# A change to a kernel

A Trainium2 kernel in raw Bass. Each change is traced through the code before it is run; then its result is given, and at the end why.

## The inputs

From the reference program:

~~~python
D_MODEL = 1024
BATCH = 1
SEQ = 512
DEPTH = 1
GRID_W = 64
CTX_LEN = 256
HEAD_DIM = 64
ATTN_HEADS = 8
ATTN_KV_HEADS = 2
GQA_GROUP = ATTN_HEADS // ATTN_KV_HEADS
RET_HEADS = 8
ATTN_WIDTH = ATTN_HEADS * HEAD_DIM
KV_WIDTH = ATTN_KV_HEADS * HEAD_DIM
RET_WIDTH = RET_HEADS * HEAD_DIM
MIX_WIDTH = ATTN_WIDTH + RET_WIDTH
IN_PROJ_WIDTH = ATTN_WIDTH + 2 * KV_WIDTH + 4 * RET_WIDTH
SPLITS = (ATTN_WIDTH, ATTN_WIDTH + KV_WIDTH, ATTN_WIDTH + 2 * KV_WIDTH,
          ATTN_WIDTH + 2 * KV_WIDTH + RET_WIDTH, ATTN_WIDTH + 2 * KV_WIDTH + 2 * RET_WIDTH,
          ATTN_WIDTH + 2 * KV_WIDTH + 3 * RET_WIDTH)
FFN_HIDDEN = -(-8 * D_MODEL // (3 * 256)) * 256
N_MOD = 6
QBLOCK = 128
RET_CHUNK = 128
ROPE_BASE = 10000.0
ATTN_SCALE = HEAD_DIM ** -0.5
EPS = 1e-6
N_MIXERS = 2
N_HY_LAYERS = (DEPTH + N_MIXERS - 1) // N_MIXERS
N_ML_LAYERS = DEPTH // N_MIXERS
SHORT_W = 3
HY_EMB_BANDS = 16
HY_EMB_DIM = 1 + 2 * HY_EMB_BANDS
HY_FILTER_WIDTH = 64
ML_HEADS = 4
def setup_inputs(seed=0):
    out = dict(first_inputs(seed))
    for name, value in second_inputs(seed + 1).items():
        if name != "x":
            out[name + "_2"] = value
    return out
def setup_inputs(seed=0):
    import zlib
    import numpy as np
    out = dict(_drawn_inputs(seed))
    spreads = {}
    factors = {'g_post_mix': 3.685,
     'g_pre_ffn': 2.929,
     'g_post_ffn': 3.753,
     'q_norm_g': 8.0,
     'k_norm_g': 8.0,
     'mod_b_2': 3.708,
     'norm_g_2': 8.0,
     'final_g_2': 19.845,
     'hy_b_in_2': 8.0,
     'hy_sc_b_2': 8.0,
     'hy_f_b1_2': 8.0,
     'hy_f_b2_2': 8.0,
     'hy_f_b3_2': 7.363,
     'hy_freq_2': 8.0,
     'hy_b_out_2': 200.0,
     'ffn_conv_b_2': 58.98}
    for name, (base, spread) in spreads.items():
        noise = np.random.default_rng([zlib.crc32(name.encode()), seed]).standard_normal(out[name].shape)
        drawn = base * np.exp(spread * noise) if base else spread * noise
        out[name] = jnp.asarray(drawn.astype(out[name].dtype))
    for name, factor in factors.items():
        out[name] = (out[name] * factor).astype(out[name].dtype)
    return out
~~~

## The kernel

This version passes the check below. Parts that the changes do not touch are left out, as marked.

~~~python
from contextlib import ExitStack
import numpy as np
import concourse.bass as bass
from concourse import mybir
F32 = mybir.dt.float32
F32R = mybir.dt.float32r
ALU = mybir.AluOpType
ACT = mybir.ActivationFunctionType
P = 128
D = 1024
KT = D // P
L = 512
# ... lines 13 to 24 left out
HYF = 64
# ... lines 26 to 33 left out
COLS = [("g_pre_mix", KT), ("g_post_mix", KT), ("g_pre_ffn", KT), ("g_post_ffn", KT),
# ... lines 35 to 74 left out
class Own:
    def __init__(self, eng, sem):
        self.eng, self.sem, self.n, self.i, self.per = eng, sem, 0, None, 0
# ... lines 78 to 82 left out
        self.base, self.i, self.per = self.n, i, per
    def repeat(self, i):
        self.n, self.i = self.base, i
    def leave(self, times):
# ... lines 87 to 93 stand in the diff
        BASE = (nc.sbuf_base + 63) // 64 * 64
        K = 1024
        COLB = 4096
        colt = sb("colt", 0, [P, NCOL])
# ... lines 98 to 105 left out
        ident = sb("ident", o_mat + 1536, [P, P])
# ... lines 107 to 112 left out
        o_t = o_ws + 4 * U2 * 4
        o_h = o_t + 20 * K
        H = sb("H", o_h, [P, 2, KT, L], F32R)
        Y = sb("Y", o_h, [P, KT, L])
        o_r = o_h + 32 * K
        assert BASE + o_r + 102 * K <= nc.sbuf_usable_end, (BASE + o_r + 102 * K, nc.sbuf_usable_end)
        sqb = sb("sqb", o_t, [P, 2, L])
        rstd = sb("rstd", o_t + 4 * K, [P, L])
        rstdc = sb("rstdc", o_t + 16 * K, [P, LC])
        accc = sb("accc", o_t + 17 * K, [P, LC])
        tb = sb("tb", o_t + 6 * K, [P, 4, L])
        acc = sb("acc", o_t + 14 * K, [P, L])
        rtmp = sb("rtmp", o_t + 18 * K, [P, L])
# ... lines 126 to 138 left out
        KR = sb("KR", o_r + 38 * K, [P, NPAIR, LA])
# ... lines 140 to 142 left out
        VT = sb("VT", o_t, [P, 2, LA])
        RU = sb("RU", o_t + 6 * K, [P, 2, LA])
# ... lines 145 to 147 left out
        RM = sb("RM", o_t + 18 * K, [P, L])
# ... lines 149 to 158 left out
        KD = [[sb("KD00", o_t, [P, 512]), sb("KD01", o_t + 2 * K, [P, 512])],
              [sb("KD10", o_t + 4 * K, [P, 512]), sb("KD11", o_t + 16 * K, [P, 512])]]
        QFB = sb("QFB", o_t, [P, 2, 2, L])
        pr = sb("pr", o_t + 8 * K, [P, 2, L])
        Dm = sb("Dm", o_t + 12 * K, [P, 8, P])
        gsq = sb("gsq", o_t + 16 * K, [P, 2, L])
        PA = sb("PA", o_r + 38 * K, [P, 6, L])
        PB = sb("PB", o_t, [P, 6, L])
        mfirst = [sb(f"mfirst{i}", o_h + 4 * K * i, [P, U1]) for i in range(8)] + \
                 [sb(f"mfirst{i}", o_r + 24 * K + 4 * K * (i - 8), [P, U1]) for i in range(8, 12)]
        mring = [sb("mring0", o_t + 8 * K, [P, D]), sb("mring1", o_t + 16 * K, [P, D]), sb("mring2", o_r + 96 * K, [P, D])]
        mwin = [sb("mwin0", o_r + 50 * K, [P, D]), sb("mwin1", o_r + 54 * K, [P, D])]
        sink_w = sb("sink_w", o_r + 81 * K, [P, D], mybir.dt.bfloat16)
        Ym = sb("Ym", o_r, [P, KT, L])
        hid = sb("hid", o_r, [P, 2, FT, L], F32R)
# ... lines 174 to 185 stand in the diff
        HM = sb("HM", o_r, [P, 4, D])
        fwo = sb("fwo", o_r + 88 * K, [P, 2, D])
        fdif = sb("fdif", o_r + 96 * K, [P, D])
        absum = sb("absum", o_r + 96 * K, [P, D])
        fz = sb("fz", o_r + 100 * K, [P, 2, P])
        cb_ = sb("cb_", o_t, [P, 2, L + 2])
        ca = sb("ca", o_t + 5 * K, [P, 2, L])
        zN = sb("zN", o_r, [P, 4, 512])
        zs = sb("zs", o_r + 88 * K, [P, 4, 512])
# ... lines 195 to 200 stand in the diff
        centre = sb("centre", o_r + 74 * K, [P, P])
        upw = sb("upw", o_r + 80 * K, [P, 2, 2, U1], F32R)
        PS = stack.enter_context(nc.psum_tensor("PS", [P, 8, 512], F32))
# ... lines 204 to 207 left out
        def sem(name):
            return stack.enter_context(nc.semaphore(name))
# ... lines 210 to 212 left out
        s_x = sem("s_x")
        s_xc = sem("s_xc")
        s_rope = sem("s_rope")
# ... lines 216 to 222 stand in the diff
        s_out = sem("s_out")
        wload = [sem(f"wload{i}") for i in range(RAW)]
        w_hi = sem("w_hi")
# ... lines 226 to 267 left out
        y_b, y_c, y_z, z_tr, z_n, z_f, z_e, z_b, z_y = (
            sem("y_b"), sem("y_c"), sem("y_z"), sem("z_tr"), sem("z_n"), sem("z_f"), sem("z_e"), sem("z_b"),
# ... lines 270 to 274 left out
        k_abs, k_sum, k_inv = sem("k_abs"), sem("k_sum"), sem("k_inv")
# ... lines 276 to 304 left out
        def spectrum(c, f, part):
            return KS[:, c, (1, 0, 2, 3)[2 * f + part // 2], part % 2, :]
# ... lines 307 to 357 left out
        def _(sp):
            def load(name, i, dst_slot, src):
                sp.dma_start(wraw[:, dst_slot, 0:WIDTH[name]], src).then_inc(wload[dst_slot], 16)
# ... lines 361 to 380 left out
            sp.dma_start(colt[:, :], cols).then_inc(s_cols, 16)
            for v in range(2):
                sp.dma_start(crow_t[:, v, :], crow[:, 2 * v]).then_inc(s_crow, 16)
            def load_first(x):
                if x < RAW:
                    load("mod_a", x, x, w["mod_a"][x])
                else:
                    sp.dma_start(mfirst[x - RAW][:, :], mod_x[x - RAW]).then_inc(mfirst_on[x - RAW], 16)
            sp.dma_start(ones[:, :], mats[0]).then_inc(s_small, 16)
            for x in range(6):
                load_first(x)
            for k0 in (0, KT // 2):
                sp.dma_start(X[:, k0:k0 + KT // 2, :], xT[:, k0:k0 + KT // 2]).then_inc(s_x, 16)
            for x in range(6, 13):
                load_first(x)
            sp.dma_start(Xc[:, :, :], ctxT).then_inc(s_xc, 16)
            for x in range(13, 16):
                load_first(x)
            for j, m in ((1, bones), (2, swap), (3, ident)):
                sp.dma_start(m[:, :], mats[j]).then_inc(s_small, 16)
            def load_beside(k):
                if k >= 2:
                    sp.wait_ge(m_rd, k - 1)
                sp.dma_start(mwin[k % 2][:, :], mod_w[k]).then_inc(mw_on[k % 2], 16)
            for i in range(22):
# ... lines 406 to 410 left out
                if i == 1:
                    sp.dma_start(posb[:, :], posT).then_inc(s_feat, 16)
                    sp.dma_start(fwb[:, :, :], fw).then_inc(s_feat, 16)
                if i == 2:
                    sp.dma_start(ropet[:, :, :], rope).then_inc(s_rope, 16)
                if i == 6:
                    sp.wait_ge(n_h, 2 * KT)
                    sp.dma_start(rd[:, :, :], rdist).then_inc(s_rd, 16)
# ... lines 419 to 421 left out
            sp.dma_start(crow_t[:, 1, :], crow[:, 1]).then_inc(s_crow, 16)
            for i in range(8):
                load_static("w_out", i)
            def load_mod(k):
                sp.wait_ge(m_rd, MOD_B + k - MRING + 1)
                sp.dma_start(mring[k % MRING][:, :], mod_c[k]).then_inc(mload[k % MRING], 16)
            for x in range(2 * FT + 16):
                if x < 2 * FT:
                    load_static("ffn_in", x)
                else:
                    load_static("ffn_out", x - 2 * FT)
                    if x == 2 * FT + 7:
                        sp.wait_ge(w_done, ORD["ffn_out"])
                        sp.dma_start(dect[:, 0, :, :], decay[0]).then_inc(s_dec[0], 16)
                    elif x == 2 * FT + 9:
                        sp.wait_ge(m_rd, MOD_B + MOD_C)
                        sp.dma_start(fwo[0:HYF, :, :], fwout[0]).then_inc(s_hyc, 16)
                        sp.dma_start(fwo[HYF:P, :, :], fwout[1]).then_inc(s_hyc, 16)
                    elif x == 2 * FT + 11:
                        sp.dma_start(dect[:, 1, :, :], decay[1]).then_inc(s_dec[1], 16)
# ... lines 442 to 444 left out
                    for k in ffn_mods(x - MOD_LEAD):
                        load_mod(k)
            for i in range(RAW):
# ... lines 448 to 454 stand in the diff
            for i in range(8):
                load_static("hy_out", i)
            load_loop("up", 0, 2 * FT // RAW)
# ... lines 458 to 470 left out
        def split_hi(act, name, i, r=None, after=None):
# ... lines 472 to 478 left out
            nc.scalar.activation(split_parts(name, i, r)[0], wraw[:, g % RAW, 0:n], ACT.Copy).then_inc(w_hi, 1)
        def split_lo(dve, name, i, r=None):
# ... lines 481 to 484 left out
            nc.vector.tensor_tensor(part_lo, wraw[:, g % RAW, 0:n], part_hi.bitcast(F32), ALU.subtract).then_inc(w_lo, 1)
# ... lines 486 to 510 left out
        def _(pe):
# ... lines 512 to 572 left out
            def aux(n):
                if n < NV:
# ... lines 575 to 579 left out
                    for t in range(LA // P):
                        dst = PS[:, 6 + t // 4, (t % 4) * P:(t % 4 + 1) * P]
                        if n == 0:
                            tr = nc.tensor.transpose(dst, VT[:, n % 2, t * P:(t + 1) * P], ident[:, :])
                        else:
                            tr = nc.tensor.matmul(dst, VT[:, n % 2, t * P:(t + 1) * P], centre[:, :], start=True,
                                                  stop=True)
                    tr.then_inc(v_tr, 1)
# ... lines 588 to 601 left out
            def key_transposes(i):
# ... lines 603 to 608 left out
                for t in range(NPAIR):
                    tr = nc.tensor.transpose(PS[:, 2, t * P:(t + 1) * P], KR[:, t, j * P:(j + 1) * P],
                                             ident[:, :])
                tr.then_inc(k_tr, 1)
# ... lines 613 to 873 left out
                with pe.Fori(1, 3) as i:
                    four(i, False)
                four(3, False, True)
# ... lines 877 to 889 stand in the diff
            BANK_FREE = ((0, 0, 0, 0, 1, 2, 3, 4), (5, 6, 7, 9, 0, 0, 0, 0))
            def filter_spectrum(c, outs):
                for o in outs:
# ... lines 893 to 896 left out
                    for i, (table, plane, r) in enumerate(terms):
                        mm = nc.tensor.matmul(PS[:, spectrum_bank(c, o), :], fw4[:, table, :],
# ... lines 899 to 910 left out
            filter_tile(7)
            filter_spectrum(1, range(2))
            pe.wait_ge(k_e, 8)
# ... lines 914 to 920 stand in the diff
                for j in range(KT):
                    mm = nc.tensor.matmul(PS[:, 7, j:j + 1], absum[:, j * P:(j + 1) * P], ones[:, 0:1],
                                          start=True, stop=True)
# ... lines 924 to 934 left out
            def z_transposes(c):
                if c:
                    pe.wait_ge(z_n, 4)
                    pe.wait_ge(z_b, 2)
                else:
                    pe.wait_ge(k_e, 16)
# ... lines 941 to 960 stand in the diff
                    filter_sums()
# ... lines 962 to 991 stand in the diff
                for par in range(2):
                    for n in range(4):
                        a, f = 2 * par + n // 2, n % 2
                        mm = nc.tensor.matmul(PS[:, inverse_bank(j), par * 256:(par + 1) * 256],
# ... lines 996 to 1011 left out
        def _(act):
# ... lines 1013 to 1026 left out
            def square(q, src, n=L):
                if q >= 2:
                    act.wait_ge(n_acc, acc_base(q // KT) + q % KT - 1)
                SC.activation(sqb[:, q % 2, 0:n], src, ACT.Square).then_inc(n_sq, 1)
# ... lines 1031 to 1089 left out
            for n in range(22):
# ... lines 1091 to 1097 left out
                if n < NV:
                    if n >= 2:
                        act.wait_ge(v_tr, n - 1)
                    own(SC.activation(VT[:, n % 2, 0:L], lat, ACT.Copy))
                    SC.activation(VT[:, n % 2, L:LA], ctx, ACT.Copy).then_inc(q_ev, 1)
# ... lines 1103 to 1109 left out
                if normed_head(n):
                    g = col("k_g") if n == NV else col("q_g")
                    own(SC.activation(SQ[:, 0:L], lat, ACT.Square))
                    if n == NV:
                        own(SC.activation(SQ[:, L:LA], ctx, ACT.Square))
                        own(SC.activation(RU[:, n % 2, L:LA], ctx, ACT.Copy, scale=g))
                    SC.activation(RU[:, n % 2, 0:L], lat, ACT.Copy, scale=g).then_inc(q_ev, 1)
                elif n < NG:
                    own(SC.activation(KR[:, n - 6, L:LA], ctx, ACT.Copy, scale=HD**-0.5))
                    SC.activation(RU[:, n % 2, 0:L], lat, ACT.Copy, scale=HD**-0.5).then_inc(q_ev, 1)
                elif n < NQA:
                    SC.activation(G[:, n - NG, :], lat, ACT.Silu).then_inc(q_ev, 1)
                else:
                    SC.activation(RU[:, n % 2, 0:L], lat, ACT.Copy).then_inc(q_ev, 1)
# ... lines 1124 to 1134 left out
                elif n in (18, 19):
# ... lines 1136 to 1138 left out
                    SC.activation(Kst[own_rows, e, :], KA[own_rows, :], ACT.Copy).then_inc(a_kh, 1)
                elif n == 20:
                    for e in range(2):
                        own_rows, _ = head_rows(e)
                        SC.activation(K2[own_rows, e, :], KA[own_rows, :], ACT.Copy).then_inc(a_kh, 1)
            def query_high(t):
# ... lines 1145 to 1150 left out
                for e in range(2):
                    own_rows, _ = head_rows(e)
                    SC.activation(q_high(t, e)[own_rows, :], QA[own_rows, t, :], ACT.Copy).then_inc(a_qh, 1)
            def ret_out(t):
# ... lines 1155 to 1158 left out
                SC.activation(QR[:, t, :], out_bank(t), ACT.Copy).then_inc(r_o, 1)
# ... lines 1160 to 1165 left out
            def gn_high(t):
                act.wait_ge(g_val, t + 1)
                SC.activation(H[:, 0, 4 + t, :], G[:, t, :], ACT.Copy).then_inc(g_hi, 1)
            def shift_high(h):
# ... lines 1170 to 1172 left out
                SC.activation(q_low(t, e)[other, :], PS[other, 4, :], ACT.Copy).then_inc(a_mh, 1)
# ... lines 1174 to 1187 left out
            def att_high(t):
                act.wait_ge(a_o, 2 * (t + 1))
                SC.activation(H[:, 0, t, :], R[:, t % 2, :], ACT.Copy).then_inc(a_h, 1)
# ... lines 1191 to 1235 left out
            for n in range(8):
# ... lines 1237 to 1240 left out
                SC.activation(Ym[:, n, :], PS[:, n % 2, :], ACT.Copy).then_inc(n_y, 1)
# ... lines 1242 to 1253 left out
            def ffn_four(i, first, last):
                for u in range(4):
# ... lines 1256 to 1265 left out
                    else:
                        act.wait_ge(h_val, i * 2 + (j + 1))
                        SC.activation(hid[:, 0, i * 2 + j, :], hv[:, j, :], ACT.Copy).then_inc(h_hi, 1)
# ... lines 1269 to 1272 left out
            def down_four(i, last):
                for u in range(4):
# ... lines 1275 to 1278 left out
                    if u % 2:
                        act.wait_ge(n_acc, i * 2 + (acc_base(4) + j - 1))
                        SC.activation(sqb[:, j, :], PS[:, j, :], ACT.Square).then_inc(n_sq, 1)
                        SC.activation(Y[:, i * 2 + j, :], PS[:, j, :], ACT.Copy).then_inc(n_y, 1)
# ... lines 1283 to 1294 left out
            def spectrum_out(c, outs):
                for o in outs:
                    act.wait_ge(k_f, 8 * c + o + 1)
                    SC.activation(KS[:, c, o // 2, o % 2, :], PS[:, spectrum_bank(c, o), :], ACT.Copy).then_inc(k_e, 1)
# ... lines 1299 to 1335 left out
            def z_tokens(c):
                if c:
                    act.wait_ge(z_f, 8)
# ... lines 1339 to 1350 stand in the diff
                    absolute(1)
                elif n == 8:
                    act.wait_ge(k_max, 2)
# ... lines 1354 to 1368 stand in the diff
                SC.activation(H[:, 0, j, :], yv[:, j % 2, :], ACT.Copy).then_inc(i_hi, 1)
            for j in range(KT):
                act.wait_ge(i_mm, j + 1)
                if j >= 2:
                    act.wait_ge(i_val, j - 1)
                SC.activation(yt[:, j % 2, :].rearrange("p (m r) -> p r m", r=2),
                              PS[:, inverse_bank(j), :].rearrange("p (r m) -> p r m", r=2), ACT.Copy,
# ... lines 1376 to 1444 left out
            def up_high(i, j):
                act.wait_ge(h_val, i * 2 + (FT + j + 1))
                SC.activation(hid[:, 0, i * 2 + j, :], hv[:, j % 2, :], ACT.Copy).then_inc(h_hi, 1)
            def up_four(i, first, last):
                for u in range(4):
                    act.wait_ge(w_done, i * 4 + (ORD["up"] + u + 1))
                    j = u // 2
                    if u % 2 == 0:
                        SC.activation(der("taps", 9 * j, 9), colt[:, bass.ds(i * 18 + (COL["conv_w"] + 9 * j), 9)],
                                      ACT.Copy).then_inc(h_tp, 1)
                        SC.activation(cva[:, j, :, :].rearrange("p a b -> p (a b)"), PS[:, u, :], ACT.Copy,
# ... lines 1456 to 1492 left out
        def _(pool):
            own = Own(pool, s_pool)
            PL = nc.gpsimd
            def sums(k, n=L, kts=range(KT)):
                for kt in kts:
# ... lines 1498 to 1505 left out
                    else:
                        pool.wait_ge(n_acc, acc_base(k) + kt)
                        PL.tensor_tensor(acc_of(k), acc_of(k), sqb[:, q % 2, 0:n], ALU.add).then_inc(n_acc, 1)
            def abs_sum(c):
# ... lines 1510 to 1512 left out
                own(PL.tensor_tensor(absum[:, cs], HP[:, 0, cs], HP[:, 1, cs], ALU.add))
                own(PL.tensor_tensor(absum[:, cs], absum[:, cs], HP[:, 2, cs], ALU.add))
                PL.tensor_tensor(absum[:, cs], absum[:, cs], HP[:, 3, cs], ALU.add).then_inc(k_sum, 1)
# ... lines 1516 to 1532 left out
            for h in range(8):
                PL.tensor_scalar(Dm[:, h, :], rd[:, 0, :], der("lg_f", h), None, ALU.mult)
                own(PL.tensor_scalar(dtmp[:, :], rd[:, 1, :], der("lg_b", h), None, ALU.mult))
                ins = PL.tensor_tensor(Dm[:, h, :], Dm[:, h, :], dtmp[:, :], ALU.add)
# ... lines 1537 to 1542 left out
            PL.tensor_tensor(Dm[:, :, :], Dm[:, :, :], ident[:, :].unsqueeze(1).to_broadcast([P, 8, P]),
                             ALU.add).then_inc(r_dm, 1)
# ... lines 1545 to 1568 left out
        def _(dve):
            own = Own(dve, s_dve)
            VE = nc.vector
            def stt(o, a, s, b, op0=ALU.mult, op1=ALU.add):
                return VE.scalar_tensor_tensor(out=o, in0=a, scalar=s, in1=b, op0=op0, op1=op1)
            def scaled(k, src, gain, kts, n=L):
                for kt in kts:
                    if kt == 0:
                        dve.wait_ge(n_rs, k + 1)
                    if kt < KT:
                        wait_buffer(dve, k * KT + kt)
                        stt(tb[:, kt % 4, 0:n], src[:, kt, 0:n], der(gain, kt), root_of(k), ALU.mult,
                            ALU.mult).then_inc(n_t, 1)
            def low(k, c, kt, h, shift, n=L):
                dve.wait_ge(n_hi, c + 1)
                stt(h[:, 1, kt, :], tb[:, kt % 4, 0:n], shift, h[:, 0, kt, :].bitcast(F32), ALU.add,
                    ALU.subtract).then_inc(n_h, 1)
# ... lines 1586 to 1598 left out
            def residual(k, kt):
                wait_tile(dve, k, kt)
                VE.tensor_tensor(X[:, kt, :], X[:, kt, :], tb[:, kt % 4, :], ALU.add).then_inc(n_x, 1)
            def residuals(k, src, gain, kts=range(KT)):
                for kt in kts:
                    wait_tile(dve, k, kt)
                    VE.tensor_tensor(X[:, kt, :], X[:, kt, :], tb[:, kt % 4, :], ALU.add).then_inc(n_x, 1)
# ... lines 1606 to 1660 left out
            VE.tensor_tensor(der("mod", 0, 2 * MOD_ON_PE), PS[:, 7, 0:2 * MOD_ON_PE], col("b_mod", 0, 2 * MOD_ON_PE),
                             ALU.add).then_inc(m_cols, 1)
# ... lines 1663 to 1705 left out
            def key_low(e):
                rows, other = head_rows(e)
                dve.wait_ge(a_kh, e + 1)
                VE.tensor_tensor(Kst[other, e, :], KA[rows, :], Kst[rows, e, :].bitcast(F32),
                                 ALU.subtract).then_inc(a_kl, 1)
# ... lines 1711 to 1742 left out
            for n in range(23):
# ... lines 1744 to 1757 left out
                elif m >= 0 and roped(m):
# ... lines 1759 to 1771 left out
                    if not normed_q:
                        VE.tensor_tensor(dst, dst, RM[:, :], ALU.add).then_inc(q_done, 1)
# ... lines 1774 to 1801 left out
            def query_low(t, *only):
                for e in only or range(2):
# ... lines 1804 to 1806 left out
                    VE.tensor_tensor(q_low(t, e)[rows, :], QA[rows, t, :], q_high(t, e)[rows, :].bitcast(F32),
                                     ALU.subtract).then_inc(a_ql, 1)
# ... lines 1809 to 1823 left out
            def shift_low(h):
# ... lines 1825 to 1828 left out
                VE.tensor_tensor(q_low(t, e)[rows, :], PS[rows, 4, :], q_low(t, e)[rows, :].bitcast(F32),
                                 ALU.subtract).then_inc(a_ml, 1)
# ... lines 1831 to 1835 left out
            def att_low(t):
                dve.wait_ge(a_h, t + 1)
                VE.tensor_tensor(H[:, 1, t, :], R[:, t % 2, :], H[:, 0, t, :].bitcast(F32),
                                 ALU.subtract).then_inc(a_lo, 1)
# ... lines 1840 to 1846 left out
            def gn_low(t):
                dve.wait_ge(g_hi, t + 1)
                VE.tensor_tensor(H[:, 1, 4 + t, :], G[:, t, :], H[:, 0, 4 + t, :].bitcast(F32),
                                 ALU.subtract).then_inc(g_h, 1)
# ... lines 1851 to 1920 left out
            stt(der("a_ffn", 0, KT), mod_pair(4, 0), 1.0, col("g_pre_ffn", 0, KT), ALU.add,
# ... lines 1922 to 1928 left out
            def ffn_four(i, first, last):
                for u in range(4):
# ... lines 1931 to 1937 left out
                    if u % 2:
# ... lines 1939 to 1944 left out
                        VE.tensor_tensor(hid[:, 1, i * 2 + j, :], hv[:, j, :], hid[:, 0, i * 2 + j, :].bitcast(F32),
                                         ALU.subtract).then_inc(h_lo, 1)
# ... lines 1947 to 1950 left out
            def filter_weights():
                dve.wait_ge(s_hyc, 32)
                own(VE.tensor_tensor(fdif[HYF:P, :], fwo[0:HYF, 0, :], fwo[0:HYF, 1, :], ALU.subtract))
                own(VE.tensor_tensor(fwo[0:HYF, 0, :], fwo[0:HYF, 0, :], fwo[0:HYF, 1, :], ALU.add))
# ... lines 1955 to 1971 left out
            own(stt(der("a_hy", 0, KT), der("mod2", KT, KT), 1.0, col("g_hy", 0, KT), ALU.add, ALU.mult))
            own(VE.tensor_tensor(der("p_hy", 0, KT), der("mod2", 2 * KT, KT), col("hy_b_out", 0, KT), ALU.mult))
            stt(der("a_ffn2", 0, KT), der("mod2", 4 * KT, KT), 1.0, col("g_ffn2", 0, KT), ALU.add,
# ... lines 1975 to 1987 left out
            own(VE.tensor_tensor(der("mx", 0, 3 * KT), der("mx", 0, 3 * KT), col("hy_sc_b", 0, 3 * KT), ALU.add))
            def lows_5(kts):
                lows(5, 3 * KT, H, lambda kt: mod2_col(0, kt), X, "a_hy", kts)
            def filter_spectra(c, step):
                s, t = KS[:, c, :, :, :], kT[c]
                if step == 0:
                    dve.wait_ge(k_e, 8 * (c + 1))
                    own(VE.tensor_tensor(t[:, :, :], s[:, 0, :, :], s[:, 1, :, :], ALU.subtract))
                    own(VE.tensor_tensor(s[:, 0, :, :], s[:, 0, :, :], s[:, 1, :, :], ALU.add))
                elif step == 1:
                    own(VE.tensor_tensor(s[:, 1, :, :], s[:, 0, :, :], s[:, 2, :, :], ALU.add))
                    own(VE.tensor_tensor(s[:, 0, :, :], s[:, 0, :, :], s[:, 2, :, :], ALU.subtract))
                else:
                    own(VE.tensor_tensor(s[:, 2, :, :], t[:, :, :], s[:, 3, :, :], ALU.add))
                    VE.tensor_tensor(s[:, 3, :, :], t[:, :, :], s[:, 3, :, :], ALU.subtract).then_inc(k_k, 1)
# ... lines 2003 to 2006 left out
            def add_squares(kts):
                for kt in kts:
# ... lines 2009 to 2013 left out
                    else:
                        dve.wait_ge(n_acc, acc_base(5) + kt)
                        VE.tensor_tensor(acc[:, :], acc[:, :], sqb[:, q % 2, :], ALU.add).then_inc(n_acc, 1)
# ... lines 2017 to 2035 left out
            def hy_unit(n):
# ... lines 2037 to 2039 left out
                part = ca[:, n % 2, :]
                own(stt(part, cb_[:, n % 2, 0:L], col("hy_sc_w", 3 * n), part))
                stt(part if n < 16 else X0[:, n - 16, :], cb_[:, n % 2, 2:L + 2], col("hy_sc_w", 3 * n + 2),
                    part).then_inc(y_c, 1)
# ... lines 2044 to 2057 stand in the diff
                k_re, k_im = spectrum(k // 2, f, 2 * d), spectrum(k // 2, f, 2 * d + 1)
                re, im = zp[2 * d][:, :], zp[2 * d + 1][:, :]
                VE.tensor_tensor(re, z_re, k_re, ALU.mult)
                own(VE.tensor_tensor(im, z_im, k_im, ALU.mult))
                VE.tensor_tensor(re, re, im, ALU.subtract)
                VE.tensor_tensor(z_re, z_re, k_im, ALU.mult)
                own(VE.tensor_tensor(z_im, z_im, k_re, ALU.mult))
                own(VE.tensor_tensor(z_re, z_re, z_im, ALU.add))
            def z_final(k):
                to = [spectrum(k // 2, k % 2, part) for part in range(4)]
                VE.tensor_tensor(to[0], zp[0][:, :], zp[2][:, :], ALU.add)
                VE.tensor_tensor(to[2], zp[0][:, :], zp[2][:, :], ALU.subtract)
                VE.tensor_tensor(to[1], zs[:, 0, :], zs[:, 2, :], ALU.add)
                VE.tensor_tensor(to[3], zs[:, 0, :], zs[:, 2, :], ALU.subtract).then_inc(z_y, 1)
                dve.wait_ge(z_y, k + 1)
            STEPS = {0: (0, 0), 2: (0, 1), 4: (1, 0), 5: (0, 2), 6: (1, 1), 7: (1, 2)}
            for n in range(24):
# ... lines 2075 to 2078 left out
                    magnitudes(0)
                elif n == 3:
                    magnitudes(1)
                elif n == 8:
# ... lines 2083 to 2097 stand in the diff
                    z_products(1, 1)
# ... lines 2099 to 2113 stand in the diff
            z_final(3)
            split_lo(dve, "hy_out", 0)
            def inv_low(j):
                dve.wait_ge(i_hi, j + 1)
                VE.tensor_tensor(H[:, 1, j, :], yv[:, j % 2, :], H[:, 0, j, :].bitcast(F32),
                                 ALU.subtract).then_inc(i_h, 1)
            for j in range(KT):
                dve.wait_ge(i_ev, j + 1)
                own(stt(yt[:, j % 2, :], Z[:, j, :], col("hy_bias", j), yt[:, j % 2, :]))
# ... lines 2123 to 2129 left out
            for n in range(6):
                split_lo(dve, "hy_out", n + 2)
                dve.wait_ge(o_ev, n + 1)
                VE.tensor_tensor(X[:, n, :], X[:, n, :], hyt[:, n % 2, :], ALU.add).then_inc(n_x, 1)
            split_lo(dve, "up", 0)
            def half_residual(n, half):
                cs = half_of(half * KT)
                dve.wait_ge(o_ev, n + 1 + 2 * half)
                VE.tensor_tensor(X[:, n, cs], X[:, n, cs], hyt[:, n % 2, cs],
                                 ALU.add).then_inc(t_x if half == 0 else n_x, 1)
# ... lines 2140 to 2147 left out
            def half_low(i):
                dve.wait_ge(n_hi, 4 * KT + i + 1)
                stt(H[:, 1, i % KT, half_of(i)], tb[:, i % 4, 0:HL], mod2_col(3, i % KT),
                    H[:, 0, i % KT, half_of(i)].bitcast(F32), ALU.add, ALU.subtract).then_inc(n_h, 1)
# ... lines 2152 to 2170 left out
            def up_low(i, j):
                dve.wait_ge(h_hi, i * 2 + (FT + j + 1))
                VE.tensor_tensor(hid[:, 1, i * 2 + j, :], hv[:, j % 2, :], hid[:, 0, i * 2 + j, :].bitcast(F32),
                                 ALU.subtract).then_inc(h_lo, 1)
# ... lines 2175 to 2224 left out
def tables():
    f32 = np.float32
    m = np.zeros((4, P, P), f32)
# ... lines 2228 to 2233 left out
    inv_freq = (f32(10000.0) ** (-np.arange(n_freq, dtype=f32) / f32(n_freq))).astype(f32)
    tok = np.arange(L)
    ang = np.concatenate([(tok // GRID_W).astype(f32)[:, None] * inv_freq, (tok % GRID_W).astype(f32)[:, None] * inv_freq],
                         axis=1).T
    ang = np.tile(ang, (4, 1))
    sign = np.where(i % HD < HALF, -1.0, 1.0).astype(f32)[:, None]
    rope = np.stack([np.cos(ang), np.sin(ang) * sign], 1).astype(f32)
    d = (i[None, :] - i[:, None]).astype(f32)
    rdist = np.stack([np.maximum(d, 0), np.maximum(-d, 0), np.broadcast_to(i[None, :] + 1, (P, P)),
                      np.broadcast_to(P - i[None, :], (P, P))], 1).astype(f32)
    t = np.linspace(0.0, 1.0, L, dtype=f32)[:, None]
    w = (f32(TWO_PI) * np.arange(L, dtype=f32)[:, None] / f32(L)).astype(f32)
    bands = np.linspace(1e-4, BANDS - 1, BANDS, dtype=f32)[None, :]
    pos = np.ascontiguousarray(np.concatenate([t, np.cos(bands * w), -np.sin(bands * w)], 1).T.astype(f32))
    deltas = np.linspace(np.log(1e-2) / 1.5, np.log(1e-2) / 0.3, D, dtype=f32)
    dec = np.exp(-t * np.abs(deltas)).astype(f32)
    tokens = [np.arange(L)[r::4] for r in range(4)]
    decay = np.stack([dec[x] for x in tokens]).reshape(4, P, 2, D // 2).transpose(2, 1, 0, 3)
    decay = np.ascontiguousarray(decay)
# ... lines 2253 to 2268 stand in the diff
    k, n = w_.shape
    u = w_.reshape(k // P, P, n // P, P).transpose(2, 1, 0, 3)
    if order is not None:
        u = u[order]
    return np.ascontiguousarray(u.reshape(len(u), P, k))
def rows_of(w_):
    return np.ascontiguousarray(w_.T.reshape(-1, P, w_.shape[0]))
def half_units(w_):
    u = units(w_)
    return np.ascontiguousarray(u.reshape(-1, P, 2, U2).transpose(0, 2, 1, 3).reshape(-1, P, U2))
def kernel(**a):
# ... lines 2280 to 2297 left out
    weights = dict(
# ... lines 2299 to 2302 left out
    def rep(v):
        return np.broadcast_to(v.reshape(1, -1), (P, v.size))
    def two(v):
        return np.concatenate([v, v]).reshape(P, 1)
    sc_w = a["hy_sc_w_2"][0].reshape(3, 3 * KT, P)[:, hy_order]
    parts = dict(
# ... lines 2309 to 2312 left out
        hy_b_in=columns(a["hy_b_in_2"][0])[:, hy_order], hy_sc_w=sc_w.transpose(2, 1, 0).reshape(P, -1),
        hy_sc_b=columns(a["hy_sc_b_2"][0])[:, hy_order], hy_bias=columns(a["hy_bias_2"][0]),
        hy_b_out=columns(a["hy_b_out_2"][0]),
        conv_w=a["ffn_conv_w_2"][0].reshape(9, FT, P).transpose(2, 1, 0).reshape(P, -1),
        conv_b=columns(a["ffn_conv_b_2"][0]), q_g=two(a["q_norm_g"][0]), k_g=two(a["k_norm_g"][0]),
        dec_f=rep(a["ret_decay_fwd"][0]), dec_b=rep(a["ret_decay_bwd"][0]),
        dec_p=np.concatenate([np.repeat(a["ret_decay_" + n][0].reshape(NPAIR, 2), HD, 1).T for n in ("fwd", "bwd")], 1),
        key_pos=np.stack([P - 1 - np.arange(P), 2 * P - 1 - np.arange(P), np.arange(P), P + np.arange(P)], 1),
        sel=(np.arange(P) % 32 == 0).reshape(P, 1), freq=two(a["hy_freq_2"][0]),
        fb1=two(a["hy_f_b1_2"][0]), fb2=two(a["hy_f_b2_2"][0]), fb3=two(a["hy_f_b3_2"][0]),
        eps=np.full((P, 1), EPS, np.float32),
        c=np.stack([columns(a["c"][0]), columns(a["c_ctx"]), columns(a["c_2"][0])], 2).reshape(P, -1))
    cols = np.concatenate([parts[name] for name, _ in COLS], 1).astype(np.float32)
    fw = np.zeros((HYF, 3, HYF), np.float32)
    fw[0:2 * BANDS + 1, 0] = a["hy_f_w1_2"][0]
    fw[:, 1] = a["hy_f_w2_2"][0]
    fw[:, 2] = a["hy_f_w3_2"][0]
    def tiles(x):
        return np.ascontiguousarray(x[0].T.reshape(KT, P, -1).transpose(1, 0, 2))
    f_out = a["hy_f_wout_2"][0].reshape(HYF, 2, D)
    arrays = dict(xT=tiles(a["x"]), ctxT=tiles(a["ctx"]), cols=cols, fw=fw, mod_x=first[RAW:], mod_w=rows[:MOD_W], mod_c=rows[MOD_B:],
                  crow=np.stack([rep(a["c"][0]), rep(a["c_2"][0]), rep(a["c_ctx"])], 1), fwout=np.stack([f_out, np.repeat(f_out[:, 1:], 2, 1)]), **tables())
# ... lines 2335 to 2342 left out
    build(nc, w=waps, out=out, **aps)
    r = run_bass_kernel_spmd(nc, [arrays], core_ids=[0])
    y = np.asarray(r.results[0]["out"])
    return np.ascontiguousarray(y.transpose(1, 0, 2).reshape(D, L).T)[None]
~~~

## The check

Each version is built for the chip and then run in the instruction-level simulator with its race detector on. The run must end, and the outputs must be finite and agree with the reference within bounds. A version can fail by a data race, a semaphore race, a deadlock, NaN or inf, wrong values, a read of memory that it has not written, or a refusal by the build. The simulator fills memory that was never written with NaN and refuses most reads of bytes that still belong to an earlier tile.

## Change 1, to the kernel above

~~~diff
--- before.py
+++ after.py
@@ -87,7 +87,7 @@
         assert self.n - self.base == self.per, (self.n - self.base, self.per)
         self.n = self.base + times * self.per
         self.i = None
-def build(nc, xT, ctxT, cols, mats, w, rope, rdist, crow, mod_x, mod_w, mod_c, posT, fw, fwout, decay, fwd, fwd4, inv, out):
+def build(nc, xT, ctxT, cols, mats, w, rope, rdist, crow, mod_x, mod_w, mod_c, posT, fw, fwout, decay, fwd4, inv, out):
     def sb(name, at, shape, dt=F32):
         return nc.alloc_sbuf_tensor_at(name, shape, dt, offset=BASE + at)
     with ExitStack() as stack:
@@ -174,12 +174,11 @@
         sl = sb("sl", o_t, [P, 2, L])
         hv = sb("hv", o_t + 4 * K, [P, 2, L])
         cva = sb("cva", o_t + 14 * K, [P, 2, ROWS, GRID_W])
-        fwdt = sb("fwdt", o_r + 80 * K, [P, 4, 2, 256])
         invt = sb("invt", o_r + 8 * K, [P, 4, 2, 256])
         dect = sb("dect", o_h + 16 * K, [P, 2, 4, 512])
         KS = sb("KS", o_r + 16 * K, [P, 2, 4, 2, 512])
         kT = [sb("kT0", o_r + 88 * K, [P, 2, 512]), sb("kT1", o_r, [P, 2, 512])]
-        fw4 = sb("fw4", o_r + 64 * K, [P, 10, P])
+        fw4 = sb("fw4", o_r + 80 * K, [P, 10, P])
         Z = sb("Z", o_r + 64 * K, [P, KT, L])
         X0 = sb("X0", o_r + 48 * K, [P, KT, L])
         HP = sb("HP", o_r + 48 * K, [P, 4, D])
@@ -195,6 +194,9 @@
         zp = [sb("zp0", o_r + 96 * K, [P, 512]), sb("zp1", o_r + 98 * K, [P, 512]),
               sb("zp2", o_t + 11 * K, [P, 512]), sb("zp3", o_t + 13 * K, [P, 512])]
         zE = sb("zE", o_t + 15 * K, [P, 2, 512])
+        zF = [sb("zF0", o_r + 48 * K, [P, 2, 512]), sb("zF1", o_r + 72 * K, [P, 2, 512])]
+        zA = [sb("zA0", o_r + 52 * K, [P, 2, 512]), sb("zA1", o_r + 76 * K, [P, 2, 512])]
+        zB = sb("zB", o_r + 64 * K, [P, 4, 512])
         yt = sb("yt", o_t, [P, 2, L])
         yv = sb("yv", o_t + 4 * K, [P, 2, L])
         hyt = sb("hyt", o_t + 16 * K, [P, 2, L])
@@ -216,7 +218,6 @@
         s_rd = sem("s_rd")
         s_crow = sem("s_crow")
         s_hyc = sem("s_hyc")
-        s_fwd = sem("s_fwd")
         s_fw4 = sem("s_fw4")
         s_dec = [sem("s_dec0"), sem("s_dec1")]
         s_inv = sem("s_inv")
@@ -448,7 +449,6 @@
                 load_static("hy_in", i)
             sp.wait_ge(w_done, ORD["hy_in"])
             sp.dma_start(fw4[:, :, :], fwd4).then_inc(s_fw4, 16)
-            sp.dma_start(fwdt[:, :, :, :], fwd).then_inc(s_fwd, 16)
             load_loop("hy_in", RAW, 5)
             sp.wait_ge(k_sum, 2)
             sp.dma_start(invt[:, :, :, :], inv).then_inc(s_inv, 16)
@@ -877,13 +877,6 @@
             pairs("ffn_in", 2 * KT, h_sl, 0, h_val, 0)
             down("ffn_out", 0, n_y, KT)
             total(4)
-            def spectrum_part(a, cos_src, sin_src, c, f, b0):
-                src = cos_src if a % 2 == 0 else sin_src
-                for mt in range(2):
-                    mm = nc.tensor.matmul(PS[:, b0 + a, :], fwdt[:, a, mt, f * P:(f + 1) * P],
-                                          src[:, (a // 2) * 2 + mt, c * 512:(c + 1) * 512], start=mt == 0,
-                                          stop=mt == 1)
-                return mm
             SPECTRUM_TERMS = (((0, 0, 0),), ((1, 1, 0),), ((4, 0, 2),), ((5, 1, 2),),
                               ((2, 0, 1), (6, 0, 3)), ((3, 1, 1), (7, 1, 3)),
                               ((3, 0, 1), (8, 0, 3)), ((9, 1, 1), (6, 1, 3)))
@@ -914,7 +907,6 @@
             total_first(5, (4, 5))
             total_squares(5, (6, 7))
             filter_spectrum(1, range(2, 8))
-            pe.wait_ge(s_fwd, 16)
             def filter_sums():
                 pe.wait_ge(k_sum, 2)
                 pe.wait_ge(k_e, 16)
@@ -941,20 +933,22 @@
                 for j in range(4):
                     pe.wait_ge(y_z, 4 * c + j + 1)
                     for g in range(4):
-                        par, mt = g // 2, g % 2
-                        tr = nc.tensor.transpose(PS[:, 2 + g, j * P:(j + 1) * P],
-                                                 Z[:, 4 * c + j, mt * 256 + par:(mt + 1) * 256:2], ident[:, :])
+                        tr = nc.tensor.transpose(PS[:, 2 + g, j * P:(j + 1) * P], Z[:, 4 * c + j, g:L:4], ident[:, :])
                         if j == 3:
                             tr.then_inc(z_tr, 1)
-            def z_spectrum(k, parts):
-                for a in parts:
-                    if a == 0:
-                        pe.wait_ge(z_n, 4 * (k // 2 + 1))
-                        if k:
-                            pe.wait_ge(z_b, k)
-                        else:
-                            pe.wait_ge(k_inv, 1)
-                    spectrum_part(a, zN, zN, 0, k % 2, 4).then_inc(z_f, 1)
+            def z_spectrum(c, r):
+                if r == 0:
+                    pe.wait_ge(z_n, 4 * (c + 1))
+                elif r == 1:
+                    if c == 0:
+                        pe.wait_ge(k_inv, 1)
+                    else:
+                        pe.wait_ge(z_e, 4)
+                elif r == 3:
+                    pe.wait_ge(z_e, 4 * c + 2)
+                for part in range(2):
+                    nc.tensor.matmul(PS[:, (2, 6, 4, 2)[r] + part, :], fw4[:, 2 * r + part, :], zN[:, r, :], start=True,
+                                     stop=True).then_inc(z_f, 1)
             for n in range(24):
                 hy_unit(n)
                 if n == 7:
@@ -962,30 +956,24 @@
                 elif n == 8:
                     z_transposes(0)
                 elif n == 9:
-                    z_spectrum(0, (0, 1))
+                    z_spectrum(0, 0)
+                    z_spectrum(0, 1)
                 elif n == 10:
-                    z_spectrum(0, (2, 3))
-                elif n == 12:
-                    z_spectrum(1, (0, 1))
-                elif n == 13:
-                    z_spectrum(1, (2, 3))
+                    z_spectrum(0, 2)
+                    z_spectrum(0, 3)
                 elif n == 16:
                     z_transposes(1)
                 elif n == 17:
-                    z_spectrum(2, (0, 1))
+                    z_spectrum(1, 0)
+                    z_spectrum(1, 1)
                 elif n == 18:
-                    z_spectrum(2, (2, 3))
-                elif n == 20:
-                    z_spectrum(3, (0, 1))
-                elif n == 21:
-                    z_spectrum(3, (2, 3))
+                    z_spectrum(1, 2)
+                    z_spectrum(1, 3)
             pe.wait_ge(s_inv, 16)
             for j in range(KT):
                 if j % 4 == 0:
                     pe.wait_ge(z_y, j // 2 + 2)
                     if j == 0:
-                        pe.wait_ge(z_n, 8)
-                    else:
                         pe.wait_ge(z_b, 4)
                 elif j == 2:
                     pe.wait_ge(y_b, 24)
@@ -1339,12 +1327,15 @@
                 for g in range(4 * c, 4 * c + 4):
                     act.wait_ge(z_tr, g + 1)
                     SC.activation(zN[:, g % 4, :], PS[:, 2 + g % 4, :], ACT.Copy).then_inc(z_n, 1)
-            def z_even(k):
-                if k:
-                    act.wait_ge(z_b, k)
-                for a in range(2):
-                    act.wait_ge(z_f, 4 * k + a + 1)
-                    SC.activation(zE[:, a, :], PS[:, 4 + a, :], ACT.Copy).then_inc(z_e, 1)
+            def z_copies(c):
+                if c:
+                    act.wait_ge(z_b, 2)
+                else:
+                    act.wait_ge(k_sum, 2)
+                for r in range(2):
+                    for part in range(2):
+                        act.wait_ge(z_f, 8 * c + 2 * r + part + 1)
+                        SC.activation((zE, zF[c])[r][:, part, :], PS[:, (2, 6)[r] + part, :], ACT.Copy).then_inc(z_e, 1)
             for n in range(24):
                 hy_unit(n)
                 if n == 1:
@@ -1354,15 +1345,11 @@
                     act.wait_ge(k_k, 2)
                     z_tokens(0)
                 elif n == 9:
-                    z_even(0)
-                elif n == 12:
-                    z_even(1)
+                    z_copies(0)
                 elif n == 16:
                     z_tokens(1)
                 elif n == 17:
-                    z_even(2)
-                elif n == 20:
-                    z_even(3)
+                    z_copies(1)
             act.wait_ge(y_c, 25)
             def inv_high(j):
                 act.wait_ge(i_val, j + 1)
@@ -2044,14 +2031,26 @@
                 if n < 16 and n % 2:
                     dve.wait_ge(y_c, n + 2)
                     VE.tensor_tensor(Z[:, n // 2, :], ca[:, 0, :], ca[:, 1, :], ALU.mult).then_inc(y_z, 1)
-            def z_sums(k):
-                dve.wait_ge(z_e, 2 * (k + 1))
-                dve.wait_ge(z_f, 4 * (k + 1))
-                for part in range(2):
-                    VE.tensor_tensor(zs[:, part, :], zE[:, part, :], PS[:, 6 + part, :], ALU.add)
-                VE.tensor_tensor(zs[:, 2, :], zE[:, 0, :], PS[:, 6, :], ALU.subtract)
-                VE.tensor_tensor(zs[:, 3, :], zE[:, 1, :], PS[:, 7, :], ALU.subtract).then_inc(z_b, 1)
-                dve.wait_ge(z_b, k + 1)
+            def z_fold_even(c):
+                dve.wait_ge(z_e, 4 * c + 2)
+                dve.wait_ge(z_f, 8 * c + 6)
+                VE.tensor_tensor(zB[:, 0:2, :], zE[:, :, :], PS[:, 4:6, :], ALU.subtract)
+                VE.tensor_tensor(zs[:, 0:2, :], zE[:, :, :], PS[:, 4:6, :], ALU.add).then_inc(z_b, 1)
+                dve.wait_ge(z_b, 2 * c + 1)
+            def z_fold_odd(c):
+                dve.wait_ge(z_e, 4 * c + 4)
+                dve.wait_ge(z_f, 8 * c + 8)
+                VE.tensor_tensor(zA[c][:, :, :], zF[c][:, :, :], PS[:, 2:4, :], ALU.add)
+                VE.tensor_tensor(zB[:, 2, :], zF[c][:, 1, :], PS[:, 3, :], ALU.subtract)
+                VE.tensor_tensor(zB[:, 3, :], PS[:, 2, :], zF[c][:, 0, :], ALU.subtract).then_inc(z_b, 1)
+                dve.wait_ge(z_b, 2 * c + 2)
+            def z_sums(c, f):
+                if f == 0:
+                    own(VE.tensor_tensor(zs[:, 2:4, :], zs[:, 0:2, :], zA[c][:, :, :], ALU.subtract))
+                    own(VE.tensor_tensor(zs[:, 0:2, :], zs[:, 0:2, :], zA[c][:, :, :], ALU.add))
+                else:
+                    VE.tensor_tensor(zs[:, 2:4, :], zB[:, 0:2, :], zB[:, 2:4, :], ALU.subtract)
+                    own(VE.tensor_tensor(zs[:, 0:2, :], zB[:, 0:2, :], zB[:, 2:4, :], ALU.add))
             def z_products(k, d):
                 f = k % 2
                 z_re, z_im = zs[:, 2 * d, :], zs[:, 2 * d + 1, :]
@@ -2083,15 +2082,17 @@
                     dve.wait_ge(k_col, 1)
                     VE.reciprocal(der("inv_norm", 0, KT), PS[:, 7, 0:KT]).then_inc(k_inv, 1)
                 elif n == 10:
-                    z_sums(0)
+                    z_fold_even(0)
                 elif n == 11:
+                    z_fold_odd(0)
+                    z_sums(0, 0)
+                elif n == 12:
                     z_products(0, 0)
-                elif n == 12:
+                elif n == 13:
                     z_products(0, 1)
-                elif n == 13:
+                elif n == 14:
                     z_final(0)
-                elif n == 14:
-                    z_sums(1)
+                    z_sums(0, 1)
                 elif n == 15:
                     z_products(1, 0)
                 elif n == 16:
@@ -2099,15 +2100,17 @@
                 elif n == 17:
                     z_final(1)
                 elif n == 18:
-                    z_sums(2)
+                    z_fold_even(1)
+                    z_fold_odd(1)
                 elif n == 19:
+                    z_sums(1, 0)
+                elif n == 20:
                     z_products(2, 0)
-                elif n == 20:
+                elif n == 21:
                     z_products(2, 1)
-                elif n == 21:
+                elif n == 22:
                     z_final(2)
-                elif n == 22:
-                    z_sums(3)
+                    z_sums(1, 1)
                 elif n == 23:
                     z_products(3, 0)
             z_products(3, 1)
@@ -2253,16 +2256,15 @@
     base = np.concatenate([np.arange(P), 255 - np.arange(P)]) + 0.5
     sense = np.where(np.arange(256) < P, 1.0, -1.0)
     mm = np.arange(256)
-    fwd, inv = np.zeros((P, 4, 2, 256)), np.zeros((P, 4, 2, 256))
+    inv = np.zeros((P, 4, 2, 256))
     for a in range(4):
         th = TWO_PI * np.outer(2 * mm + a // 2, base) / (2 * L)
         fm = np.cos(th) if a % 2 == 0 else np.sin(th) * sense
-        fwd[:, a] = fm.reshape(2, P, 256).transpose(1, 0, 2)
         inv[:, a] = fm.T.reshape(2, P, 256).transpose(1, 0, 2) / L / D
     th4 = [TWO_PI * np.outer(4 * np.arange(P) + r, np.arange(P) + 0.5) / (2 * L) for r in range(4)]
     fwd4 = [fn(th) for th in th4 for fn in (np.cos, np.sin)] + [-np.sin(th4[3]), -np.cos(th4[1])]
     fwd4 = np.stack(fwd4, 1).astype(f32)
-    return dict(fwd4=fwd4, mats=m, rope=rope, rdist=rdist, posT=pos, decay=decay, fwd=fwd.astype(f32), inv=inv.astype(f32))
+    return dict(fwd4=fwd4, mats=m, rope=rope, rdist=rdist, posT=pos, decay=decay, inv=inv.astype(f32))
 def columns(v):
     return v.reshape(-1, P).T
 def units(w_, order=None):
~~~

### Trace

1. Inventory, in diff order.
- `build` and `tables()` lose `fwd`. `fwdt`, `s_fwd`, its DMA and `pe.wait_ge(s_fwd, 16)` go.
- `fw4` moves from `o_r`+64K to +80K, 10*128*4 = 5K.
- New SBUF: `zF0` 48-52K, `zF1` 72-76K, `zA0` 52-56K, `zA1` 76-80K, `zB` 64-72K, all from `o_r`.
- PE: `spectrum_part` goes. Transposes take tokens `g:L:4`. `z_spectrum(c, r)` writes bank pairs 2-3, 6-7, 4-5, 2-3 and raises `z_f` by 8 per c. The inverse waits `z_b` 4 at j=0, and its `z_n` wait goes.
- ACT: `z_copies(c)` fills `zE` and `zF[c]`, with four `z_e` per c.
- DVE: `z_fold_even`, `z_fold_odd` and `z_sums(c, f)`, with two `z_b` per c and a new schedule over n.

2. Does anything still need the removed `fwdt`? Its only printed reader was `spectrum_part`, which is removed too. `fw4` at 80-85K takes part of the old 80-88K, loaded behind the same `sp.wait_ge(w_done, ORD["hy_in"])`. The next printed tenant is `upw`, whose first split comes after `hy_out` splits, hence after `z_f` 16 has been waited on by DVE. The PE wait on `s_fw4` is in left-out lines of the filter stage. The last table index in `z_spectrum` is 2*3+1 = 7, below 10.

3. PSUM, c=0. Transposes fill banks 2-5, ACT copies them out, and `z_n` reaches 4. PE r=0 waits for 4 and writes 2 and 3. r=1 writes 6 and 7 after `k_inv` 1, that is, after the reciprocal of bank 7; bank 6's spectrum copies are covered by `k_e` 16. r=2 writes 4 and 5, already drained. r=3 reuses 2 and 3 after `z_e` 2, when ACT has copied both r=0 parts.

4. PSUM, c=1. `z_transposes(1)` waits `z_n` 4 and `z_b` 2. `z_b` 2 is raised by the last op of `z_fold_odd(0)`, so DVE's reads of 4-5 and 2-3 are over. r=1 waits `z_e` 4, the copy of bank 7. r=3 waits `z_e` 6. Each refill has its drain wait, so no bank meets two engines here. The inverse waits `z_b` 4, after the last fold read; `z_n` 8 is implied by that chain. `inverse_bank` is not printed.

5. Counts and cycles. ACT `z_copies(0)` waits `z_f` 1, 2, 3, 4. PE gives 1-4 at n=9, then r=3 at n=10 needs `z_e` 2, which needs `z_f` no higher than 2, and `k_sum` 2, which PE itself waited for at n=7. DVE at n=10 waits `z_e` 2 and `z_f` 6; at n=11 `z_e` 4 and `z_f` 8. For c=1: ACT waits 9-12, DVE `z_e` 6 with `z_f` 14, then 8 with 16. `z_tokens(1)` waits `z_f` 8, now all four residues of c=0, so `zN` is free. `z_copies(1)` waits `z_b` 2, which DVE reaches at n=11. No cycle appears.

6. DVE operand rules. The fold instructions have one PSUM tensor and one SBUF tensor each. `PS[:, 4:6, :]` spans two banks along the free dimension, matching `[P, 2, 512]`. The Trainium skill says a second PSUM tensor input would read as zeros; there is none. All tensors start at partition 0.

7. Same-engine reads after writes. `z_fold_even` ends with a `z_b` increment and a wait, covering the preceding `zB` write. `z_fold_odd` does likewise for `zA` and `zB[2:4]`. In `z_sums(c, 0)`, the differences go to `zs[:, 2:4]` with `own` before `zs[:, 0:2]` is overwritten. In f=1 the last op is owned and later in the DVE queue. `z_final(0)` reads `zs` and waits `z_y` before `z_sums(0, 1)` replaces it. This part is ordered.

8. New addresses against `HP` and `X0`. `zF0` and `zA0` lie on `HP` 48-56K. ACT waits `k_sum` 2 before `zF0`, and had waited for the spectrum matmuls before that. `zA0` follows `z_e` 4. `X0` tiles 0-3 are written at n = 16 to 19, while the last read of `zA0` is `z_sums(0, 0)` at n=11. These lifetimes are disjoint.

9. New addresses against `Z`. `Z` is at `o_r`+64K, 8*512*4 = 16K, hence 64-80K, with tile j at 64K + 2K*j. `zB` 64-72K is exactly `Z` 0-3, `zF1` is `Z` 4-5, `zA1` is `Z` 6-7. Is `Z` dead by then? The transposes are: the `z_f` waits put them first. So there is no unordered access.

10. But there is another reader: in the inverse loop, `own(stt(yt[:, j % 2, :], Z[:, j, :], col("hy_bias", j), yt[:, j % 2, :]))` for j = 0 to 7. It is the bias term, inverse result plus `hy_bias * z`. The sole printed writer of `Z` is the product `ca[:, 0, :] * ca[:, 1, :]` at odd n < 16, and nothing restores it after n=15. Neither the diff nor the printed code changes that reader.

11. Followed to values: at j=0, `Z[:, 0, :]` is `zB[:, 0, :]`, the c=1 result of `zE - PS[:, 4]`, laid out tokens by channels. j=3 reads `zB[:, 3, :]`; j=4 reads `zF1` part 0, the r=1 cosine spectrum; j=7 reads `zA1` part 1. All are finite sums over up to 128 tokens, on the wrong axes. They are multiplied by a per-channel bias and enter `yt`, then `H`, `hy_out` and the residual `X`. In the old code all eight `Z` tiles survived to this point.

12. Can the race detector object first? `zB` and `zA1` are written by DVE itself with completion waits. `zF1` is written by ACT, and DVE waited `z_e` 8 before the final loop. The late reads are ordered and the bytes were written, so there is no race and no NaN. Whether the simulator treats overlapping fixed-address tensors as an earlier tile's bytes is not decisive: this kernel overlays such buffers throughout.

13. Weighing. Synchronisation and banks close. The certain fault on every schedule is the lost `Z` at the bias step, finite and large wherever `hy_bias` is not zero. The only escape is a zero or negligible `hy_bias_2`, whose draw is not printed. The forecast is wrong values.

Verdict before the run: it gives wrong values (chance of passing: 6 in 100).

### Result

The version read memory that it had not written, or went out of bounds.

~~~text
RuntimeError: Attempt to read data for sbuf tensor Z_140 (id: 97) accessed memory that's potentially conflicting with
  - zB_161 (line 92, 
~~~

## Trying a fix

Steps 9 to 11 found it: the bias `stt` still reads `Z`. The message names that reader's tensor, `Z_140`, id 97, and `zB_161`; the list is cut after "line 92". `zF1` and `zA1` at +72K and +76K make the same slip, so all three must leave `Z`.

~~~diff
--- before.py
+++ after.py
@@ -195,7 +195,7 @@
               sb("zp2", o_t + 11 * K, [P, 512]), sb("zp3", o_t + 13 * K, [P, 512])]
         zE = sb("zE", o_t + 15 * K, [P, 2, 512])
-        zF = [sb("zF0", o_r + 48 * K, [P, 2, 512]), sb("zF1", o_r + 72 * K, [P, 2, 512])]
-        zA = [sb("zA0", o_r + 52 * K, [P, 2, 512]), sb("zA1", o_r + 76 * K, [P, 2, 512])]
-        zB = sb("zB", o_r + 64 * K, [P, 4, 512])
+        zF = [sb("zF0", o_r + 48 * K, [P, 2, 512]), X0[:, 4:6, :]]
+        zA = [sb("zA0", o_r + 52 * K, [P, 2, 512]), X0[:, 6:8, :]]
+        zB = zN
         yt = sb("yt", o_t, [P, 2, L])
         yv = sb("yv", o_t + 4 * K, [P, 2, L])
~~~

`Z` keeps its bytes. `zN[:, 0:2]` is overwritten after `z_f` 8c+6, `zN[:, 2:4]` after 8c+8. `z_sums(0, 1)` at n=14 precedes `y_z` 8, hence `z_tr` 5 and ACT's refill. The `X0` views die at n=18 and 19, before tile 4 arrives at n=20. No space is added. Risks are the tighter reuse and left-out lines, among them `inverse_bank`. Chance of passing: 87 in 100.

The patched version passed the check.

The pass confirms that moving `zB`, `zF1` and `zA1` off `Z` closes the refusal, though the version was not run on a chip. It cures the fault and gives up none of the change: folds, waits and schedule stay. The `zN` and `X0` placements were tested together, so neither is proven alone. The `X0` views fit only while `z_fold_odd(1)` precedes the write of tile 4 at n=20 and `z_sums(1, 0)` precedes the write of tile 6 at n=22. The try assumed that no left-out line uses the new places in between; the pass supports this, but the printed code does not show it.

## Why change 1 failed

The rule is the check's own: most reads are refused when their bytes now belong to another tensor. Before change 1 the copies and sums of the forward transform went only to `zE` and `zs`, which lie off `Z`, so all eight tiles kept their name until the bias step. That the refused read is the one at j=0 is likely, since the c=0 transposes precede the first `zB` write.

A chip has no such refusal. By the code's addresses it would add finite spectrum data in place of `Z`, scaled by `hy_bias`: wrong values unless that bias is negligible (not run).

The trace in hindsight. Steps 9 to 11 found the overwritten `Z` and its late reader. Step 12 went wrong in turning this into a failure: "Whether the simulator treats overlapping fixed-address tensors as an earlier tile's bytes is not decisive". It took the existing overlays as proof that reads across them are allowed. An overlay passes when each tensor is rewritten under its own name before it is read. Here nothing writes `Z` again after n=15, while `zB` is written at n=18. The refusal comes before any comparison with the reference, so step 13 ranked the wrong failure first. Its "only escape", a zero or negligible `hy_bias_2`, is no escape in this check either, because the read is refused whatever its factor is.

Step 11 also calls the `zB` data "tokens by channels". The forward matmul contracts the tokens, so its rows are frequencies. Its "up to 128 tokens" is short too: `zB[:, 0, :]` combines the r=0 and r=2 transforms, 256 tokens in all.

To carry over. When new scratch tensors are laid over an old buffer at fixed addresses, find the old buffer's last reader under its own name, including one in a later loop. Most reads after the overlay's write, with no write of those bytes under the old name in between, are refused by this simulator before any values are compared.
